# A change to a kernel

A Trainium2 kernel in raw Bass. Each change is traced through the code before it is run; then its result is given, and at the end why.

## The inputs

From the reference program:

~~~python
D_MODEL = 1024
BATCH = 1
SEQ = 1024
DEPTH = 1
DEC_BATCH = 8
DEC_SEQ = 1
PAST_LEN = 256
PAGE_SIZE = 128
SSM_INNER = 2 * D_MODEL
SSM_HEAD_DIM = 64
SSM_HEADS = SSM_INNER // SSM_HEAD_DIM
SSM_GROUPS = 4
SSM_STATE = 128
SSM_CONV = 4
SSM_CHUNK = 128
SSM_GN = SSM_GROUPS * SSM_STATE
SSM_CONV_DIM = SSM_INNER + 2 * SSM_GN
ATTN_HEAD_DIM = 64
ATTN_HEADS = D_MODEL // ATTN_HEAD_DIM
ATTN_KV_HEADS = 4
ATTN_WIDTH = ATTN_HEADS * ATTN_HEAD_DIM
IDX_HEADS = 4
IDX_DIM = 64
IDX_WEIGHT_SCALE = IDX_HEADS ** -0.5 * IDX_DIM ** -0.5
TOPK_MAX = 256
Q_BLOCK = 128
ROPE_THETA = 10000.0
FFN_HIDDEN = ((8 * D_MODEL + 3 * 256 - 1) // (3 * 256)) * 256
NORM_EPS = 1e-6
IN_SPLITS = (SSM_INNER, SSM_INNER, SSM_GN, SSM_GN, SSM_HEADS,
             ATTN_WIDTH, ATTN_KV_HEADS * ATTN_HEAD_DIM, ATTN_KV_HEADS * ATTN_HEAD_DIM,
             IDX_HEADS * IDX_DIM, IDX_DIM, IDX_HEADS, D_MODEL, D_MODEL)
IN_DIM = sum(IN_SPLITS)
kernel_name = 'ssd_dsa_gated_hybrid_step'
~~~

The reference program's inputs, by name, type and shape:

~~~text
x_prompt: float32 [1, 1024, 1024]
x_sample: float32 [8, 1, 1024]
cache_k: float32 [1, 20, 128, 4, 64]
cache_v: float32 [1, 20, 128, 4, 64]
cache_kidx: float32 [1, 20, 128, 64]
state_conv: float32 [1, 8, 3, 3072]
state_ssm: float32 [1, 8, 32, 64, 128]
page_table: int32 [8, 2]
c_prompt: float32 [1, 1024]
c_sample: float32 [8, 1024]
w_ada: float32 [1, 1024, 6144]
b_ada: float32 [1, 6144]
norm1_g: float32 [1, 1024]
w_in: float32 [1, 1024, 9060]
conv_w: float32 [1, 4, 3072]
conv_b: float32 [1, 3072]
dt_bias: float32 [1, 32]
a_log: float32 [1, 32]
d_skip: float32 [1, 32]
ssm_norm_g: float32 [1, 2048]
w_proj_ssm: float32 [1, 2048, 1024]
w_proj_attn: float32 [1, 1024, 1024]
w_out: float32 [1, 1024, 1024]
norm2_g: float32 [1, 1024]
w_ffn_in: float32 [1, 1024, 5632]
w_ffn_out: float32 [1, 2816, 1024]
final_g: float32 [1024]
~~~

## The kernel

This version passes the check below. Parts that the changes do not touch are left out, as marked.

~~~python
from contextlib import ExitStack
import concourse.bass as bass
from concourse import mybir
F32 = mybir.dt.float32
F32R = mybir.dt.float32r
I32 = mybir.dt.int32
BF16 = mybir.dt.bfloat16
ALU = mybir.AluOpType
ACT = mybir.ActivationFunctionType
AX = mybir.AxisListType
P = 128
D = 1024
SEQ, DEC = 1024, 8
NT = SEQ + DEC
TT = SEQ // P
KB = D // P
TC, CW = 3, NT // 3
EPS = 1e-6
INNER, HEADS, HD, GROUPS, NST, CONV = 2048, 32, 64, 4, 128, 4
GW = INNER // GROUPS
GH = HEADS // GROUPS
XBC = INNER + 2 * GROUPS * NST
AH, KVH = 16, 4
IH = 4
# ... lines 25 to 34 left out
ATT_SCALE = HD ** -0.5
# ... lines 36 to 38 left out
RING = 3
# ... lines 40 to 44 left out
    slabs, span = [], {}
# ... lines 46 to 72 left out
def ring_landed(K, n):
    return K.landed[n % RING], 16 * sum(len(K.slabs[m]) for m in range(n % RING, n + 1, RING))
# ... lines 75 to 78 left out
        for place, src in K.slabs[n]:
            eng.dma_start(place(K.ring[:, n % RING, :]), src).then_inc(K.landed[n % RING], 16)
def slab_of(K, n, k=KB):
    return K.ring[:, n % RING, :].rearrange("p (k n) -> p k n", k=k)
def modulation(K):
    nc, A, ps = K.nc, K.A, K.ps
# ... lines 85 to 196 left out
    nc, ps = K.nc, K.ps
# ... lines 198 to 203 left out
        stat = sb("stat", [P, 4, 9])
# ... lines 205 to 279 left out
    nc, A, ps = K.nc, K.A, K.ps
# ... lines 281 to 289 left out
        gemm, out_of_ps = K.sem("qkv_in_psum"), K.sem("qkv_rows")
# ... lines 291 to 310 left out
        units = [(s, src, w, dst, h) for s in range(n_slabs) for src, w, dst in turns(s) for h in range(2)]
# ... lines 312 to 438 left out
    nc, A, ps = K.nc, K.A, K.ps
# ... lines 440 to 447 left out
        gemm, sig_done, sig_out = K.sem("gate_sums"), K.sem("gate_sigmoids"), [K.store_sem(f"gate_out{i}") for i in range(2)]
# ... lines 449 to 452 left out
        units = [(i, h) for i in range(2, TT) for h in range(IH)]
# ... lines 454 to 553 left out
def attend(K, T):
    nc, ps = K.nc, K.ps
    with ExitStack() as ctx:
# ... lines 557 to 598 left out
            def turn(n):
                i = tile(n)
                pe.wait_ge(probs, n + 1)
                for q in range(turn_groups(n), turn_groups(n) + (1 if i < 4 else 2)):
                    e = seen["prob", q]
                    bank_free(pe, e)
                    b0 = 4 * (q - turn_groups(n))
                    for b in range(b0, min(b0 + 4, i + 1)):
                        mm = nc.tensor.transpose(ps[:, 4 + e % 2, P * (b - b0):P * (b - b0) + P],
                                                 prob[:, n % 2, P * b:P * b + P], K.ident[:])
                    mm.then_inc(t_ps, 1)
# ... lines 610 to 671 left out
        def _(act):
            e = 0
            def move(upto):
                nonlocal e
                while e < upto:
# ... lines 677 to 685 left out
                    else:
                        act.wait_ge(y_ps, q + 1)
                        half = q % 2
# ... lines 689 to 691 left out
            def exp(n):
# ... lines 693 to 696 left out
                nc.scalar.activation(prob[:, n % 2, 0:L], prob[:, n % 2, 0:L], ACT.Exp, bias=nbias[:, n % 2:n % 2 + 1],
                                     scale=ATT_SCALE, accum_out=total[:, n % 2:n % 2 + 1]).then_inc(probs, 1)
# ... lines 699 to 703 left out
def attend_samples(K, T):
    nc, A, ps = K.nc, K.A, K.ps
    KP = 2
    with ExitStack() as ctx:
# ... lines 708 to 723 left out
        stat = sb("sstat", [P, 4])
# ... lines 725 to 735 left out
        def _(sp):
# ... lines 737 to 740 left out
            for cache, dst, done in (("cache_kidx", ipage, i_in), ("cache_k", kpage, k_in), ("cache_v", vpage, v_in)):
                n_pool = A[cache].shape[1]
                for b in range(DEC):
                    for j in range(NPAGE):
                        at = sp.value_load(pages[0:1, NPAGE * b + j:NPAGE * b + j + 1], min_val=0, max_val=n_pool - 1)
                        src = A[cache][0, bass.ds(at, 1)]
                        src = src.rearrange("a t d -> (a t) d" if cache == "cache_kidx" else "a t g d -> (a t) (g d)")
# ... lines 748 to 752 left out
        def _(pe):
            tr, mm = nc.tensor.transpose, nc.tensor.matmul
# ... lines 755 to 816 left out
        def _(act):
# ... lines 818 to 831 left out
            nc.scalar.activation(sp_[:], sp_[:], ACT.Exp, bias=stat[:, 1:2], scale=ATT_SCALE,
                                 accum_out=stat[:, 2:3]).then_inc(exp_done, 1)
        @block.vector
        def _(dve):
# ... lines 836 to 842 left out
            for p in range(KP):
                src = T.q_s[:, 512 * p:512 * p + 512].rearrange("b (g r d) -> b r g d", g=2, r=gq)
# ... lines 845 to 889 left out
            for p in range(KP):
                for g in range(2):
                    for odd in range(2):
                        kv = 2 * p + g
                        src = ps[HD * g:HD * g + HD, 6 + p, 0:P].rearrange("p (b k a o) -> p k a o b", k=KVH, a=2, o=2)
                        c = v.tensor_copy(T.qT[HD * odd:HD * odd + HD, 2 * kv:2 * kv + 2, SEQ:NT], src[:, kv, :, odd, :])
            c.then_inc(y_done, 1)
def steps(K, S):
    nc, A, ps = K.nc, K.A, K.ps
    NC = TT * HEADS
    W = NC + DEC
    with ExitStack() as ctx:
# ... lines 902 to 906 left out
        spread = sb("spread", [HEADS, 17])
# ... lines 908 to 917 left out
        def _(act):
            nc.scalar.activation(a_row[:], K.heads_row[:, 1, :], ACT.Exp).then_inc(a_done, 1)
            nc.scalar.activation(a_col[:], K.heads_col[:, 1:2], ACT.Exp).then_inc(a_done, 1)
            act.wait_ge(arg_ready, 1)
            nc.scalar.activation(e[:], e[:], ACT.Exp).then_inc(exp_done, 1)
            act.wait_ge(sdec_arg, 1)
            nc.scalar.activation(spread[:, 0:DEC], spread[:, 0:DEC], ACT.Exp).then_inc(sdec, 1)
            act.wait_ge(sums, 1)
            for bank, dst in ((0, S.e_acs[:].rearrange("p c h -> p (c h)")), (1, d_end[:]),
                              (2, S.c_dec[:].rearrange("p c h -> p (c h)"))):
                nc.scalar.activation(dst, ps[:, bank, 0:NC], ACT.Exp).then_inc(decays, 1)
        @block.tensor
        def _(pe):
            pe.wait_ge(dta_done, 1)
            dta = S.dta[:].rearrange("p c h -> p (c h)")
            nc.tensor.matmul(ps[:, 0, 0:NC], K.le[:], dta, start=True, stop=True)
            nc.tensor.matmul(ps[:, 1, 0:NC], K.gt[:], dta, start=True, stop=True)
            nc.tensor.matmul(ps[:, 2, 0:NC], K.ones[:], dta, start=True, stop=True).then_inc(sums, 1)
# ... lines 936 to 942 left out
        def _(dve):
# ... lines 944 to 969 left out
            v.tensor_tensor(S.dta[:], dt3, a_row[:].unsqueeze(1).to_broadcast([P, TT, HEADS]), ALU.mult).then_inc(dta_done, 1)
# ... lines 971 to 973 left out
            v.tensor_scalar(spread[:, 0:DEC], u[0:HEADS, NC:W], a_col[:], None, ALU.mult).then_inc(sdec_arg, 1)
# ... lines 975 to 980 left out
            link(v.tensor_copy(S.hx[:].rearrange("p b s -> p (b s)"), ps[:, 3, 0:17 * 16]))
def ssm(K, hT, S):
    nc, A, ps = K.nc, K.A, K.ps
    first = K.span["g0"][0]
    FBS = 6
    PW = CONV - 1 + NT
    with ExitStack() as ctx:
# ... lines 988 to 990 left out
        posts = sb("post", [P, 2, FBS, SEQ])
        z = sb("z", [P, TT, GW])
        tail = sb("tail", [P, FBS, 11])
        tail_rows = sb("tail_rows", [11, FBS, P])
        st_rows = sb("st_rows", [DEC * 3, FBS, P])
        wg = sb("wg", [P, 5, FBS])
        cx, ct = sb("cx", [P, FBS, DEC]), sb("ct", [P, FBS, DEC])
        zs, xdt_s = sb("zs", [P, 4, DEC]), sb("xdt_s", [P, 4, DEC])
        bc_diag = sb("bc_diag", [P, 2, 4, P])
        stt = sb("stt", [P, 4, 4, NST])
# ... lines 1001 to 1005 left out
        seg = sb("seg", [P, GH, P])
        m = sb("m", [P, 2, GH, P])
        xt, xdt, xw, xd = sb("xt", [P, GW]), sb("xdt", [P, 2, GW]), sb("xw", [P, 2, GW]), sb("xd", [P, 2, GW])
        y, ysq2 = sb("ssm_y", [P, 2, GW]), sb("ssm_ysq", [P, GW])
        state = sb("state", [P, GW])
        yT = sb("ssm_yT", [P, 2, 4, P])
        stat = sb("ssm_stat", [P, 4, 2])
        fin = sb("fin", [P, 4, P])
        gemm, pre_done, conv_done, post_done = K.sem("xbc_sums"), K.sem("pre_done"), K.sem("conv_done"), K.sem("post_done")
        conv_step, tails = K.sem("conv_step"), K.sem("tails_kept")
        z_ps, z_done, zs_ps, zs_done = K.sem("z_sums"), K.sem("z_done"), K.sem("zs_sums"), K.sem("zs_done")
        st_in, st_used = K.store_sem("conv_state_in"), K.sem("conv_state_turned")
        rows_ps, rows_done, rows_out = K.sem("tail_rows_in_psum"), K.sem("tail_rows_done"), K.store_sem("tail_rows_stored")
        cs_sum, cs_done = K.sem("sample_conv_sum"), K.sem("sample_conv_done")
        diag, bc_ps, bc_used = K.sem("bc_diag_done"), K.sem("bc_in_psum"), K.sem("bc_used")
        s_in, s_dec, s_new, s_out = K.store_sem("states_in"), K.sem("states_decayed"), K.sem("states_new"), K.store_sem("states_stored")
        sstep, ysq_done, yss_ps, yroot, yrooted = (K.sem(n) for n in (
            "sample_ssm_step", "ysq_done", "ysq_summed", "yroot_arg", "yroot_done"))
        seg_in, seg_ps, m_exp, m_done = K.sem("seg_in"), K.sem("seg_in_psum"), K.sem("m_exp"), K.sem("m_done")
        bcb_ps, cb_done, xt_ps, xt_done = K.sem("cb_b_in_psum"), K.sem("cb_b_done"), K.sem("xt_in_psum"), K.sem("xt_done")
        xdt_done, xw_done, xd_done = K.sem("xdt_done"), K.sem("xw_done"), K.sem("xd_done")
        yd_ps, yo_ps, sp_ps = K.sem("ydiag_in_psum"), K.sem("yoff_in_psum"), K.sem("state_in_psum")
        yo_done, s_scaled, s_done, yd_done = K.sem("yoff_done"), K.sem("state_decayed"), K.sem("state_done"), K.sem("ydiag_done")
        ystep, ygated, ysquared, ymean, yroot2, ynormed = (K.sem(n) for n in (
            "y_step", "y_gated", "y_squared", "y_mean", "y_root", "y_normed"))
        yT_ps, yT_done, yT_out = K.sem("ssm_yT_in_psum"), K.sem("ssm_yT_done"), [K.store_sem(f"ssm_yT_stored{i}") for i in range(2)]
        fin_ps, fin_done, fin_out = K.sem("final_in_psum"), K.sem("final_done"), K.store_sem("final_stored")
        old_out = K.store_sem("old_conv_rows_stored")
        block = ctx.enter_context(nc.Block())
        here = [3, 3, 2, 2, 2, 2, 2, 2]
        before = [sum(here[:c]) for c in range(TT + 1)]
        blocks_at = [[f for f in range(FBS) if before[c] < 3 * f + 3 <= before[c + 1]] for c in range(TT)]
        def feature(g, f):
# ... lines 1039 to 1082 stand in the diff
                    for k in range(2):
                        v.tensor_tensor(bc_diag[:, k], K.ident[:].unsqueeze(1).to_broadcast([P, 4, P]),
                                        cx[:, 4 + k, 4 * q:4 * q + 4].unsqueeze(2).to_broadcast([P, 4, P]), ALU.mult)\
                            .then_inc(diag, 1)
                    pool.wait_ge(s_in, 16 * 4 * (h + 1))
                    for b in range(4):
                        d = v.tensor_tensor(stt[:, b], stt[:, b],
# ... lines 1090 to 1114 stand in the diff
                        pool.wait_ge(yd_done, 2 * (n - 1))
                    xh = xt[:].rearrange("p (h d) -> p h d", d=HD)
                    def per_head(vec):
                        return vec.unsqueeze(2).to_broadcast([P, GH, HD])
                    v.tensor_tensor(xw[:, c % 2].rearrange("p (h d) -> p h d", d=HD), xh,
# ... lines 1120 to 1125 stand in the diff
                store(g, TT - 1)
# ... lines 1127 to 1138 stand in the diff
            def unit(g, j):
                f, c, u = j // TC, j % TC, FBS * TC * g + j
                if j % (2 * TC) == 0:
                    pe.wait_ge(*ring_landed(K, slab(g, f // 2)))
                if u >= 2:
                    pe.wait_ge(pre_done, u - 1)
                w = slab_of(K, slab(g, f // 2))
                for k in range(KB):
                    a = mm(ps[:, 6 + u % 2, 0:CW], w[:, k, P * (f % 2):P * (f % 2) + P],
                           hT[:, k, CW * c:CW * c + CW], start=(k == 0), stop=(k == KB - 1))
                a.then_inc(gemm, 1)
            def front(g, c):
                n = TT * g + c
                post = posts[:, g % 2]
                cols = slice(P * c, P * c + P)
                if c == 0:
# ... lines 1155 to 1160 stand in the diff
                tr(ps[:, 0, P:2 * P], post[:, 4, cols], K.ident[:])
                mm(ps[:, 0, 0:P], post[:, 4, cols], post[:, 5, cols], start=True, stop=True).then_inc(bcb_ps, 1)
                if n:
                    pe.wait_ge(xt_done, n)
                    pe.wait_ge(xdt_done, n)
                for j in range(4):
                    t = tr(ps[:, 3, P * j:P * j + P], post[:, j, cols], K.ident[:])
                t.then_inc(xt_ps, 1)
                pe.wait_ge(seg_in, n + 1)
                if n:
                    pe.wait_ge(m_exp, n)
                for half in range(2):
                    s = mm(ps[:, 1 + half, :], K.gt[:], seg[:, 4 * half:4 * half + 4, :].rearrange("p h l -> p (h l)"),
                           start=True, stop=True)
                s.then_inc(seg_ps, 1)
            def back(g, c):
                n = TT * g + c
                post = posts[:, g % 2]
                cols = slice(P * c, P * c + P)
                pe.wait_ge(m_done, n + 1)
                pe.wait_ge(xdt_done, n + 1)
                if n:
                    pe.wait_ge(yd_done, 2 * n)
                for r in range(GH):
                    d = mm(ps[:, 5, HD * r:HD * r + HD], m[:, c % 2, r, :], xdt[:, c % 2, HD * r:HD * r + HD],
                           start=True, stop=True)
                d.then_inc(yd_ps, 1)
                if c:
                    pe.wait_ge(s_done, n)
                    if n > 1:
                        pe.wait_ge(yo_done, n - g - 1)
                    mm(ps[:, 4, :], post[:, 5, cols], state[:], start=True, stop=True).then_inc(yo_ps, 1)
                pe.wait_ge(xw_done, n + 1)
                pe.wait_ge(cb_done, 2 * n + 2)
                ahead = n + 2 if c + 1 < TT else n + 1
                pe.wait_ge(xt_done, ahead)
                pe.wait_ge(xdt_done, ahead)
                if c == TT - 1:
                    pe.wait_ge(s_done, n)
                mm(ps[:, 3, :], btok[:, c % 2, :], xw[:, c % 2, :], start=True, stop=True).then_inc(sp_ps, 1)
            def turn(g, c):
                n = TT * g + c
                pe.wait_ge(ynormed, n + 1)
                pe.wait_ge(cb_done, 2 * min(n + 3, TT * (g + 1)))
                if c == TT - 1:
                    pe.wait_ge(yT_done, n)
                for j in range(4):
                    t = tr(ps[:, 0, P * j:P * j + P], y[:, c % 2, P * j:P * j + P], K.ident[:])
# ... lines 1209 to 1261 stand in the diff
                a.then_inc(yss_ps, 1)
                pe.wait_ge(z_done, 16 * (g + 1))
                pe.wait_ge(zs_done, g + 1)
                pe.wait_ge(bc_used, 2 * (g + 1))
                pe.wait_ge(yroot, g + 1)
                front(g, 0)
                for c in range(TT):
                    if c + 1 < TT:
                        front(g, c + 1)
                    if g + 1 < GROUPS:
# ... lines 1272 to 1286 stand in the diff
            def silu(g, f):
                act.wait_ge(conv_done, FBS * g + f + 1)
                a.activation(posts[:, g % 2, f, :], posts[:, g % 2, f, :], ACT.Silu).then_inc(post_done, 1)
            def keep(g, j):
                f, c, u = j // TC, j % TC, FBS * TC * g + j
                act.wait_ge(gemm, u + 1)
                if c == 0 and FBS * g + f >= 2:
                    act.wait_ge(conv_done, FBS * g + f - 1)
                    act.wait_ge(tails, FBS * g + f - 1)
                a.copy(pre[:, f % 2, CONV - 1 + CW * c:CONV - 1 + CW * c + CW], ps[:, 6 + u % 2, 0:CW]).then_inc(pre_done, 1)
            for f in range(FBS):
                for c in range(TC):
                    keep(0, TC * f + c)
# ... lines 1300 to 1377 stand in the diff
            nconv, nss, ny = [0], [0], [0]
            def link(ins, sem, count):
                count[0] += 1
                ins.then_inc(sem, 1)
                dve.wait_ge(sem, count[0])
            nconv[0] = 1
            def convolve(g, f):
                b, post, src = feature(g, f), posts[:, g % 2, f, :], pre[:, f % 2, :]
                dve.wait_ge(pre_done, 18 * g + 3 * f + 3)
                if g == 0 and f == 0:
                    dve.wait_ge(conv_step, 1)
                if g and f == 0:
                    dve.wait_ge(rows_ps, g)
                v.tensor_copy(tail[:, f, :], src[:, SEQ:PW]).then_inc(tails, 1)
                link(v.tensor_scalar(post, src[:, 0:SEQ], K.vecs[:, b:b + 1], K.vecs[:, 96 + b:97 + b], ALU.mult, ALU.add),
                     conv_step, nconv)
                for i in range(1, CONV):
                    ins = v.scalar_tensor_tensor(post, src[:, i:i + SEQ], K.vecs[:, 24 * i + b:24 * i + b + 1], post,
                                                 ALU.mult, ALU.add)
                    if i < CONV - 1:
# ... lines 1398 to 1400 left out
            for f in range(FBS):
                convolve(0, f)
            for g in range(GROUPS):
                allv = K.vecs[:, 0:120].rearrange("p (i b) -> p i b", b=24)
# ... lines 1405 to 1407 left out
                dve.wait_ge(st_used, g + 1)
                dve.wait_ge(tails, FBS * (g + 1))
                if g:
                    dve.wait_ge(cs_done, g)
                def tap(i):
                    return wg[:, i, :].unsqueeze(2).to_broadcast([P, FBS, DEC])
                old = ps[:, 5, 0:24 * FBS].rearrange("p (f b j) -> p f b j", f=FBS, j=3)
                link(v.tensor_tensor(ct[:], tail[:, :, 3:11], tap(3), ALU.mult), sstep, nss)
                link(v.tensor_tensor(ct[:], ct[:], tap(4), ALU.add), sstep, nss)
                for i in range(3):
                    w8 = tmp[:, 0, 0, 0:FBS * DEC].rearrange("p (f b) -> p f b", f=FBS)
                    link(v.tensor_tensor(w8, old[:, :, :, i], tap(i), ALU.mult), sstep, nss)
                    ins = v.tensor_tensor(ct[:], ct[:], w8, ALU.add)
                    if i < 2:
                        link(ins, sstep, nss)
                    else:
                        ins.then_inc(cs_sum, 1)
                dve.wait_ge(cs_done, g + 1)
                hx = S.hx[:, 4 * g:4 * g + 4, :]
                link(v.tensor_tensor(xdt_s[:], cx[:, 0:4, :], hx[:, :, 8:16], ALU.mult), sstep, nss)
                for q in range(2):
                    h = 2 * g + q
                    dve.wait_ge(bc_ps, 2 * h + 2)
                    dve.wait_ge(s_dec, h + 1)
                    for b in range(0, 4, 2):
                        for i in (b, b + 1):
                            bb = ps[:, 6, P * i:P * i + P].unsqueeze(1).to_broadcast([P, 4, NST])
                            t = v.tensor_tensor(tmp[:, i % 2], bb,
                                                xdt_s[:, :, 4 * q + i].unsqueeze(2).to_broadcast([P, 4, NST]), ALU.mult)
# ... lines 1437 to 1440 left out
                    t.then_inc(s_new, 1)
                    dve.wait_ge(s_new, h + 1)
                    for b in range(0, 4, 2):
# ... lines 1444 to 1448 left out
                        else:
                            t.then_inc(bc_used, 1)
                            dve.wait_ge(bc_used, h + 1)
# ... lines 1452 to 1465 left out
                def heads(vec):
                    return vec.unsqueeze(2).to_broadcast([P, GH, HD])
                def front(c):
# ... lines 1469 to 1472 left out
                    v.tensor_tensor(cbm[:, c % 2, :], ps[:, 0, 0:P], K.le[:], ALU.mult).then_inc(cb_done, 1)
                    v.tensor_copy(btok[:, c % 2, :], ps[:, 0, P:2 * P]).then_inc(cb_done, 1)
                    dve.wait_ge(xt_ps, n + 1)
                    dve.wait_ge(xt_done, n + 1)
                    if n >= 2:
                        dve.wait_ge(yd_ps, n - 1)
                    v.tensor_tensor(xdt[:, c % 2, :].rearrange("p (h d) -> p h d", d=HD),
                                    ps[:, 3, :].rearrange("p (h d) -> p h d", d=HD),
                                    heads(S.dt[:, c, GH * g:GH * g + GH]), ALU.mult).then_inc(xdt_done, 1)
                    dve.wait_ge(m_exp, n + 1)
                    dve.wait_ge(cb_done, 2 * n + 2)
                    v.tensor_tensor(m[:, c % 2], m[:, c % 2], cbm[:, c % 2, :].unsqueeze(1).to_broadcast([P, GH, P]),
                                    ALU.mult).then_inc(m_done, 1)
                def back(c):
# ... lines 1487 to 1489 left out
                    dve.wait_ge(yd_ps, n + 1)
                    dve.wait_ge(xd_done, n + 1)
                    if n >= 2:
                        dve.wait_ge(yT_ps, n - 1)
                    v.tensor_tensor(yc, ps[:, 5, :], xd[:, c % 2, :], ALU.add).then_inc(yd_done, 2)
# ... lines 1495 to 1519 left out
                def scale(c):
# ... lines 1521 to 1534 left out
def second_slabs(A):
    slabs, span = [], {}
# ... lines 1537 to 1560 left out
        self.slabs, self.span = second_slabs(K.A)
# ... lines 1562 to 1564 left out
        self.landed = [kept("raw_slab_landed0"), kept("raw_slab_landed1")]
# ... lines 1566 to 1572 left out
        for at, src in parts:
# ... lines 1574 to 1602 left out
        mm = nc.tensor.matmul(out, al, bh, start=False, stop=(i == len(terms) - 1))
    return mm
def merge(K, W, merged):
    nc, A, ps = K.nc, K.A, K.ps
# ... lines 1607 to 1609 left out
    with ExitStack() as ctx:
# ... lines 1611 to 1618 left out
        gemm, freed, done = K.sem("m_sums"), K.sem("m_bank_free"), K.sem("m_done")
# ... lines 1620 to 1632 left out
        def _(act):
            def load(q):
# ... lines 1635 to 1638 left out
                src = A["s_ssm"][KB * s:KB * s + KB] if s < 2 else A["s_att"]
# ... lines 1640 to 1710 left out
def project_out(K, W, merged, source):
    nc, A, ps = K.nc, K.A, K.ps
    first = W.span["out"][0]
    with ExitStack() as ctx:
# ... lines 1715 to 1720 left out
        x_in, gate_in, gemm = K.sem("o_x_in"), K.sem("o_gate_in"), K.sem("o_sums")
# ... lines 1722 to 1781 left out
    nc, A, ps = K.nc, K.A, K.ps
    shift, scale = K.modT[:, 2, :, :], K.modT[:, 3, :, :]
# ... lines 1784 to 1789 left out
        stat = sb("stat", [P, 4, 9])
# ... lines 1791 to 1879 left out
    nc, A, ps = K.nc, K.A, K.ps
# ... lines 1881 to 1886 left out
        silu, prod = sb("f_silu", [P, 2, CW]), sb("f_prod", [P, 2, CW])
# ... lines 1888 to 1890 left out
        stat = sb("f_stat", [P, 4, 9])
# ... lines 1892 to 2006 left out
def program(nc, A):
    K = Chip()
    K.nc, K.A = nc, A
    K.slabs, K.span = weight_slabs(A)
    A["s_sig"] = nc.dram_tensor("s_sig", (2 * KB, P, NT), F32, kind="Internal").ap()
    A["s_att"] = nc.dram_tensor("s_att", (KB, P, NT), F32, kind="Internal").ap()
    A["s_ssm"] = nc.dram_tensor("s_ssm", (2 * KB, P, SEQ), F32, kind="Internal").ap()
    A["s_x1"] = nc.dram_tensor("s_x1", (NT, D), F32, kind="Internal").ap()
    A["s_gates"] = nc.dram_tensor("s_gates", (4, P, D), F32, kind="Internal").ap()
    with ExitStack() as ctx:
        def sb(name, shape, into=None):
            return (into or ctx).enter_context(nc.sbuf_tensor(name, shape, F32))
        K.lent = []
# ... lines 2020 to 2032 left out
        K.sem = lend
# ... lines 2034 to 2037 left out
        K.store_sem = stores.__getitem__
        K.ps = ctx.enter_context(nc.psum_tensor("ps", [P, 8, 512], F32))
        K.landed = [kept(f"slab_landed{i}") for i in range(RING)]
        K.ident_in, K.const_in = kept("ident_in"), kept("const_in")
        K.ident = sb("ident", [P, P])
        K.vecs = sb("vecs", [P, 152])
        K.modT = sb("modT", [P, 4, KB, 9])
        K.ysT = sb("ysT", [P, INNER // P, DEC])
# ... lines 2046 to 2048 left out
        with ExitStack() as first:
            K.ring = sb("ring", [P, RING, SLAB], first)
            K.le, K.gt, K.ones, K.diag_off = (sb(n, [P, P], first) for n in ("le", "gt", "ones", "diag_off"))
# ... lines 2052 to 2054 left out
            hT = sb("hT", [P, KB, NT], first)
            norm_stage(K, "n1", 0, hT, x_tile)
            with ExitStack() as att:
                T = Chip()
# ... lines 2059 to 2065 left out
                with ExitStack() as keys:
                    T.kT, T.kiT = sb("kT", [P, KVH, SEQ], keys), sb("kiT", [P, SEQ], keys)
                    T.qiT = sb("qiT", [P, 2, SEQ], keys)
                    T.bias = keys.enter_context(nc.sbuf_tensor("sel_bias", [P, BIAS_AT[TT]], BF16))
# ... lines 2070 to 2105 left out
    half = HD // 2
# ... lines 2107 to 2129 left out
    arrays, A = {}, {}
# ... lines 2131 to 2134 left out
        A[name] = nc.dram_tensor(f"in_{name}", a.shape, _mybir.dt.from_np(a.dtype), kind="ExternalInput").ap()
    for name, shape in _OUTS:
        A[name] = nc.dram_tensor(f"out_{name}", shape, F32, kind="ExternalOutput").ap()
# ... lines 2138 to 2140 left out
~~~

## The check

Each version is built for the chip and then run in the instruction-level simulator with its race detector on. The run must end, and the outputs must be finite and agree with the reference within bounds. A version can fail by a data race, a semaphore race, a deadlock, NaN or inf, wrong values, a read of memory that it has not written, or a refusal by the build. The simulator fills memory that was never written with NaN and refuses most reads of bytes that still belong to an earlier tile. The race detector takes semaphore waits and drains, with what follows from them, as order. Queue order serves between TensorE's matmuls and transposes, except in the row-tile case below; on another engine it does not order a compute instruction's write after an earlier compute instruction's read, whatever the distance. It also counts as data races, when nothing orders them, two engines on one PSUM bank and 32-partition quadrant, reads included; two matmuls from different row tiles of one tiling mode into one bank and quadrant; and two Pool instructions in which different Q7 cores both read or both write the same 16 partitions, the cores being counted from each operand's start partition. A wait on an engine's compute instruction covers its earlier compute instructions. Most reads of SBUF or PSUM bytes last written under another tensor's name are refused, padding included.

## Change 1, to the kernel above

~~~diff
--- before.py
+++ after.py
@@ -1039,44 +1039,75 @@
             return 4 * g + f if f < 4 else (16 + g if f == 4 else 20 + g)
         def slab(g, i):
             return first + 5 * g + i
+        def states(g, q, name):
+            heads = A[name][0, 4 * q:4 * q + 4, GH * g:GH * g + GH]
+            return heads.rearrange("b h p n -> b (h p) n").rearrange("b (k q) n -> q b k n", q=P)
         @block.sync
         def _(sp):
+            def load_slab(g, i):
+                n = slab(g, i) + RING
+                if n < len(K.slabs):
+                    sp.wait_ge(*((gemm, 18 * g + 6 * (i + 1)) if i < 3 else (zs_ps, 2 * g + i - 2)))
+                    for place, src in K.slabs[n]:
+                        sp.dma_start(place(K.ring[:, n % RING, :]), src).then_inc(K.landed[n % RING], 16)
+            def load_conv_rows(g):
+                for f in range(FBS):
+                    c = P * feature(g, f)
+                    sp.dma_start(st_rows[:, f, :], A["state_conv"][0, :, :, c:c + P].rearrange("b j c -> (b j) c"))\
+                        .then_inc(st_in, 16)
+            def load_states(h):
+                for b in range(4):
+                    sp.dma_start(stt[:, b], states(h // 2, h % 2, "state_ssm")[:, b]).then_inc(s_in, 16)
+            def exchange_states(h):
+                sp.wait_ge(s_new, h + 1)
+                for b in range(4):
+                    sp.dma_start(states(h // 2, h % 2, "ssm_sample")[:, b], stt[:, b]).then_inc(s_out, 16)
+                if h + 1 < 2 * GROUPS:
+                    sp.wait_ge(s_out, 16 * 4 * (h + 1))
+                    sp.wait_ge(bc_used, h + 1)
+                    load_states(h + 1)
+            sp.dma_start(A["conv_sample"][0, :, 0:2, :], A["state_conv"][0, :, 1:3, :]).then_inc(old_out, 16)
+            load_conv_rows(0)
+            load_states(0)
+            for i in range(3):
+                load_slab(0, i)
             for g in range(GROUPS):
-                for i in range(5):
-                    n = slab(g, i) + RING
-                    if n < len(K.slabs):
-                        if i < 3:
-                            sp.wait_ge(gemm, 18 * g + 6 * (i + 1))
-                        else:
-                            sp.wait_ge(zs_ps, 2 * g + i - 2)
-                        for place, src in K.slabs[n]:
-                            sp.dma_start(place(K.ring[:, n % RING, :]), src).then_inc(K.landed[n % RING], 16)
+                sp.wait_ge(rows_done, 2 * (g + 1))
+                for f in range(FBS):
+                    c = P * feature(g, f)
+                    sp.dma_start(A["conv_prompt"][0, 0, :, c:c + P], tail_rows[0:3, f, :]).then_inc(rows_out, 16)
+                    sp.dma_start(A["conv_sample"][0, :, 2, c:c + P], tail_rows[3:11, f, :]).then_inc(rows_out, 16)
+                if g + 1 < GROUPS:
+                    sp.wait_ge(st_used, g + 1)
+                    load_conv_rows(g + 1)
+                load_slab(g, 3)
+                exchange_states(2 * g)
+                load_slab(g, 4)
+                exchange_states(2 * g + 1)
+                if g + 1 < GROUPS:
+                    for i in range(3):
+                        load_slab(g + 1, i)
+            sp.wait_ge(s_out, 16 * 8 * GROUPS)
+            sp.wait_ge(rows_out, 16 * 2 * FBS * GROUPS)
+            sp.wait_ge(old_out, 16)
         @block.gpsimd
         def _(pool):
             v = nc.gpsimd
             v.memset(pre[:, :, 0:CONV - 1], 0.0).then_inc(conv_step, 1)
-            pool.dma_start(A["conv_sample"][0, :, 0:2, :], A["state_conv"][0, :, 1:3, :]).then_inc(old_out, 16)
-            def rows_in(g):
-                for f in range(FBS):
-                    c = P * feature(g, f)
-                    pool.dma_start(st_rows[:, f, :], A["state_conv"][0, :, :, c:c + P].rearrange("b j c -> (b j) c"))\
-                        .then_inc(st_in, 16)
-            def states(g, q, name):
-                heads = A[name][0, 4 * q:4 * q + 4, GH * g:GH * g + GH]
-                return heads.rearrange("b h p n -> b (h p) n").rearrange("b (k q) n -> q b k n", q=P)
             def store(g, c):
                 pool.wait_ge(yT_done, TT * g + c + 1)
                 pool.dma_start(A["s_ssm"].rearrange("k p n -> p k n")[:, 4 * g:4 * g + 4, P * c:P * c + P],
                                yT[:, c % 2]).then_inc(yT_out[c % 2], 16)
-            rows_in(0)
+            def segments(g, c):
+                n = TT * g + c
+                if n:
+                    pool.wait_ge(seg_ps, n)
+                v.tensor_tensor(seg[:], K.le[:].unsqueeze(1).to_broadcast([P, GH, P]),
+                                S.dta[:, c, GH * g:GH * g + GH].unsqueeze(2).to_broadcast([P, GH, P]), ALU.mult)\
+                    .then_inc(seg_in, 1)
             for g in range(GROUPS):
                 for q in range(2):
                     h = 2 * g + q
-                    if h:
-                        pool.wait_ge(s_out, 16 * 4 * h)
-                        pool.wait_ge(bc_used, h)
-                    for b in range(4):
-                        pool.dma_start(stt[:, b], states(g, q, "state_ssm")[:, b]).then_inc(s_in, 16)
                     pool.wait_ge(cs_done, g + 1)
                     if h:
                         pool.wait_ge(bc_ps, 2 * h)
@@ -1090,25 +1121,9 @@
                                             S.hx[:, 4 * g:4 * g + 4, 4 * q + b].unsqueeze(2).to_broadcast([P, 4, NST]),
                                             ALU.mult)
                     d.then_inc(s_dec, 1)
-                    if q == 0:
-                        pool.wait_ge(rows_done, 2 * (g + 1))
-                        for f in range(FBS):
-                            c = P * feature(g, f)
-                            pool.dma_start(A["conv_prompt"][0, 0, :, c:c + P], tail_rows[0:3, f, :]).then_inc(rows_out, 16)
-                            pool.dma_start(A["conv_sample"][0, :, 2, c:c + P], tail_rows[3:11, f, :]).then_inc(rows_out, 16)
-                        if g + 1 < GROUPS:
-                            pool.wait_ge(st_used, g + 1)
-                            rows_in(g + 1)
-                    pool.wait_ge(s_new, h + 1)
-                    for b in range(4):
-                        pool.dma_start(states(g, q, "ssm_sample")[:, b], stt[:, b]).then_inc(s_out, 16)
+                segments(g, 0)
                 for c in range(TT):
                     n = TT * g + c
-                    if n:
-                        pool.wait_ge(seg_ps, n)
-                    v.tensor_tensor(seg[:], K.le[:].unsqueeze(1).to_broadcast([P, GH, P]),
-                                    S.dta[:, c, GH * g:GH * g + GH].unsqueeze(2).to_broadcast([P, GH, P]), ALU.mult)\
-                        .then_inc(seg_in, 1)
                     pool.wait_ge(xt_done, n + 1)
                     if n >= 2:
                         pool.wait_ge(sp_ps, n - 1)
@@ -1120,6 +1135,8 @@
                                     per_head(S.ddt[:, c, GH * g:GH * g + GH]), ALU.mult).then_inc(xw_done, 1)
                     v.tensor_tensor(xd[:, c % 2].rearrange("p (h d) -> p h d", d=HD), xh,
                                     per_head(K.heads_row[:, 2, GH * g:GH * g + GH]), ALU.mult).then_inc(xd_done, 1)
+                    if c + 1 < TT:
+                        segments(g, c + 1)
                     if c >= 2:
                         store(g, c - 2)
                 store(g, TT - 2)
@@ -1127,12 +1144,9 @@
                 pool.wait_ge(fin_done, g + 1)
                 pool.dma_start(A["ssm_prompt"][0, 0].rearrange("h p n -> (h p) n")[GW * g:GW * g + GW]
                                .rearrange("(k q) n -> q k n", q=P), fin[:]).then_inc(fin_out, 16)
-            pool.wait_ge(s_out, 16 * 8 * GROUPS)
-            pool.wait_ge(rows_out, 16 * 2 * FBS * GROUPS)
             for i in range(2):
                 pool.wait_ge(yT_out[i], 8 * TT * GROUPS)
             pool.wait_ge(fin_out, 16 * GROUPS)
-            pool.wait_ge(old_out, 16)
         @block.tensor
         def _(pe):
             tr, mm = nc.tensor.transpose, nc.tensor.matmul
@@ -1155,6 +1169,9 @@
                     pe.wait_ge(post_done, FBS * (g + 1))
                 if n:
                     pe.wait_ge(cb_done, 2 * n)
+                if g and c == 0:
+                    pe.wait_ge(yT_done, n)
+                    pe.wait_ge(s_done, n)
                 if c >= 2:
                     pe.wait_ge(yT_done, n - 2)
                     pe.wait_ge(s_done, n - 1)
@@ -1209,53 +1226,67 @@
                 t.then_inc(yT_ps, 1)
             for j in range(FBS * TC):
                 unit(0, j)
+            def z_unit(g, u):
+                i, t, w = u // TT, u % TT, slab_of(K, slab(g, 3 + u // TT))
+                if t == 0:
+                    pe.wait_ge(*ring_landed(K, slab(g, 3 + i)))
+                if u + g >= 2:
+                    pe.wait_ge(z_done, 2 * TT * g + u - 1)
+                if g and u == 0:
+                    pe.wait_ge(m_exp, TT * g)
+                for k in range(KB):
+                    a = mm(ps[:, 1 + u % 2, 0:256], hT[:, k, P * t:P * t + P], w[:, k, :], start=(k == 0), stop=(k == KB - 1))
+                a.then_inc(z_ps, 1)
+            def z_samples(g, i):
+                w = slab_of(K, slab(g, 3 + i))
+                if g:
+                    pe.wait_ge(fin_done, g)
+                for fb in range(2):
+                    for k in range(KB):
+                        a = mm(ps[:, 4, DEC * (2 * i + fb):DEC * (2 * i + fb) + DEC], w[:, k, P * fb:P * fb + P],
+                               hT[:, k, SEQ:NT], start=(k == 0), stop=(k == KB - 1))
+                a.then_inc(zs_ps, 1)
+            def raw_rows(g):
+                pe.wait_ge(st_in, 16 * FBS * (g + 1))
+                if g:
+                    pe.wait_ge(yd_done, 2 * TT * g)
+                for f in range(FBS):
+                    t = tr(ps[:, 5, 24 * f:24 * f + 24], st_rows[:, f, :], K.ident[0:24, 0:24])
+                t.then_inc(st_used, 1)
+                pe.wait_ge(pre_done, 18 * (g + 1))
+                pe.wait_ge(tails, FBS * (g + 1))
+                for f in range(FBS):
+                    t = tr(ps[0:11, 6 + f // 3, P * (f % 3):P * (f % 3) + P], tail[:, f, :], K.ident[:])
+                t.then_inc(rows_ps, 1)
+            def spread(g, q):
+                h = 2 * g + q
+                pe.wait_ge(diag, 2 * h + 2)
+                if q == 0:
+                    pe.wait_ge(rows_done, 2 * (g + 1))
+                else:
+                    pe.wait_ge(bc_used, h)
+                for k in range(2):
+                    mm(ps[:, 6 + k, :], K.ones[:], bc_diag[:, k].rearrange("p b n -> p (b n)"),
+                       start=True, stop=True).then_inc(bc_ps, 1)
+            def final_state(g):
+                pe.wait_ge(s_done, TT * (g + 1))
+                for j in range(4):
+                    t = tr(ps[:, 4, P * j:P * j + P], state[:, P * j:P * j + P], K.ident[:])
+                t.then_inc(fin_ps, 1)
+            for j in range(FBS * TC):
+                unit(0, j)
             for g in range(GROUPS):
-                if g:
-                    pe.wait_ge(yT_done, TT * g)
-                    pe.wait_ge(s_done, TT * g)
-                    pe.wait_ge(fin_done, g)
-                for i in range(2):
-                    n = slab(g, 3 + i)
-                    pe.wait_ge(*ring_landed(K, n))
-                    w = slab_of(K, n)
-                    for t in range(TT):
-                        u = 16 * g + 8 * i + t
-                        if u >= 4:
-                            pe.wait_ge(z_done, u - 3)
-                        if g and i == 0 and t < 4:
-                            pe.wait_ge(m_exp, TT * g)
-                            pe.wait_ge(cb_done, 2 * TT * g)
-                            pe.wait_ge(xdt_done, TT * g)
-                        for k in range(KB):
-                            a = mm(ps[:, u % 4, 0:256], hT[:, k, P * t:P * t + P], w[:, k, :],
-                                   start=(k == 0), stop=(k == KB - 1))
-                        a.then_inc(z_ps, 1)
-                    if i == 0:
-                        pe.wait_ge(pre_done, 18 * (g + 1))
-                    for fb in range(2):
-                        for k in range(KB):
-                            a = mm(ps[:, 4, DEC * (2 * i + fb):DEC * (2 * i + fb) + DEC], w[:, k, P * fb:P * fb + P],
-                                   hT[:, k, SEQ:NT], start=(k == 0), stop=(k == KB - 1))
-                    a.then_inc(zs_ps, 1)
-                    if i == 0:
-                        pe.wait_ge(st_in, 16 * FBS * (g + 1))
-                        for f in range(FBS):
-                            t = tr(ps[:, 5, 24 * f:24 * f + 24], st_rows[:, f, :], K.ident[0:24, 0:24])
-                        t.then_inc(st_used, 1)
-                        pe.wait_ge(tails, FBS * (g + 1))
-                        for f in range(FBS):
-                            t = tr(ps[0:11, 6 + f // 3, P * (f % 3):P * (f % 3) + P], tail[:, f, :], K.ident[:])
-                        t.then_inc(rows_ps, 1)
-                for q in range(2):
-                    h = 2 * g + q
-                    pe.wait_ge(diag, 2 * h + 2)
-                    if q == 0:
-                        pe.wait_ge(rows_done, 2 * (g + 1))
-                    else:
-                        pe.wait_ge(bc_used, h)
-                    for k in range(2):
-                        mm(ps[:, 6 + k, :], K.ones[:], bc_diag[:, k].rearrange("p b n -> p (b n)"),
-                           start=True, stop=True).then_inc(bc_ps, 1)
+                for u in range(2 * TT):
+                    z_unit(g, u)
+                    if u == 0 and g:
+                        turn(g - 1, TT - 1)
+                        final_state(g - 1)
+                    if u == 1:
+                        raw_rows(g)
+                    if u in (4, 12):
+                        spread(g, u // TT)
+                    if u % TT == TT - 1:
+                        z_samples(g, u // TT)
                 pe.wait_ge(ysq_done, g + 1)
                 for j in range(4):
                     a = mm(ps[:, 5, 0:DEC], K.ones[:], ysq[:, j, :], start=(j == 0), stop=(j == 3))
@@ -1272,15 +1303,12 @@
                         for j in range(before[c], before[c + 1] - 1):
                             unit(g + 1, j)
                     back(g, c)
+                    if c:
+                        turn(g, c - 1)
                     if g + 1 < GROUPS:
                         unit(g + 1, before[c + 1] - 1)
-                    if c:
-                        turn(g, c - 1)
-                turn(g, TT - 1)
-                pe.wait_ge(s_done, TT * (g + 1))
-                for j in range(4):
-                    t = tr(ps[:, 4, P * j:P * j + P], state[:, P * j:P * j + P], K.ident[:])
-                t.then_inc(fin_ps, 1)
+            turn(GROUPS - 1, TT - 1)
+            final_state(GROUPS - 1)
         @block.scalar
         def _(act):
             a = nc.scalar
@@ -1300,78 +1328,83 @@
                 if f:
                     silu(0, f - 1)
             silu(0, FBS - 1)
+            def decay(g, c):
+                n = TT * g + c
+                act.wait_ge(xt_ps, n + 1)
+                if n:
+                    act.wait_ge(xd_done, n)
+                a.copy(xt[:], ps[:, 3, :]).then_inc(xt_done, 1)
+                act.wait_ge(seg_ps, n + 1)
+                if n >= 2:
+                    act.wait_ge(yd_ps, n - 1)
+                a.activation(m[:, c % 2].rearrange("p h l -> p (h l)"), ps[:, 1:3, :].rearrange("p a n -> p (a n)"),
+                             ACT.Exp).then_inc(m_exp, 1)
+            def norm(g, c):
+                n = TT * g + c
+                act.wait_ge(ygated, n + 1)
+                if n:
+                    act.wait_ge(ysquared, n)
+                a.activation(ysq2[:], y[:, c % 2, :], ACT.Square, accum_out=stat[:, 0, c % 2:c % 2 + 1])\
+                    .then_inc(ysquared, 1)
+                act.wait_ge(ymean, n + 1)
+                a.activation(stat[:, 2, c % 2:c % 2 + 1], stat[:, 1, c % 2:c % 2 + 1], ACT.Sqrt).then_inc(yroot2, 1)
+            def out(g, c):
+                n = TT * g + c
+                act.wait_ge(yT_ps, n + 1)
+                if n >= 2:
+                    act.wait_ge(yT_out[c % 2], 16 * (n // 2))
+                for j in range(4):
+                    k = 136 + 4 * g + j
+                    o = a.activation(yT[:, c % 2, j, :], ps[:, 0, P * j:P * j + P], ACT.Copy, scale=K.vecs[:, k:k + 1])
+                o.then_inc(yT_done, 1)
+            def keep_final(g):
+                act.wait_ge(fin_ps, g + 1)
+                if g:
+                    act.wait_ge(fin_out, 16 * g)
+                a.copy(fin[:].rearrange("p k n -> p (k n)"), ps[:, 4, :]).then_inc(fin_done, 1)
             for g in range(GROUPS):
-                def z_rows(i):
-                    for t in range(TT):
-                        u = 16 * g + 8 * i + t
-                        act.wait_ge(z_ps, u + 1)
-                        if g and i == 0 and t == 0:
-                            act.wait_ge(ygated, TT * g)
-                        a.activation(z[:, t, 256 * i:256 * i + 256], ps[:, u % 4, 0:256], ACT.Silu).then_inc(z_done, 1)
-                z_rows(0)
-                act.wait_ge(rows_ps, g + 1)
-                if g:
-                    act.wait_ge(rows_out, 16 * 2 * FBS * g)
-                for half in range(2):
-                    a.copy(tail_rows[:, 3 * half:3 * half + 3, :].rearrange("p f c -> p (f c)"),
-                           ps[0:11, 6 + half, 0:3 * P]).then_inc(rows_done, 1)
-                act.wait_ge(cs_sum, g + 1)
-                a.activation(cx[:], ct[:], ACT.Silu).then_inc(cs_done, 1)
-                z_rows(1)
+                for u in range(2 * TT):
+                    i, t = u // TT, u % TT
+                    act.wait_ge(z_ps, 2 * TT * g + u + 1)
+                    if g and u == 0:
+                        act.wait_ge(ygated, TT * g)
+                    a.activation(z[:, t, 256 * i:256 * i + 256], ps[:, 1 + u % 2, 0:256], ACT.Silu).then_inc(z_done, 1)
+                    if u == 0 and g:
+                        out(g - 1, TT - 1)
+                        keep_final(g - 1)
+                    if u == 1:
+                        act.wait_ge(rows_ps, g + 1)
+                        if g:
+                            act.wait_ge(rows_out, 16 * 2 * FBS * g)
+                        for half in range(2):
+                            a.copy(tail_rows[:, 3 * half:3 * half + 3, :].rearrange("p f c -> p (f c)"),
+                                   ps[0:11, 6 + half, 0:3 * P]).then_inc(rows_done, 1)
+                        act.wait_ge(cs_sum, g + 1)
+                        a.activation(cx[:], ct[:], ACT.Silu).then_inc(cs_done, 1)
                 act.wait_ge(zs_ps, 2 * g + 2)
                 a.activation(zs[:].rearrange("p b s -> p (b s)"), ps[:, 4, 0:4 * DEC], ACT.Silu).then_inc(zs_done, 1)
                 act.wait_ge(yroot, g + 1)
                 a.activation(yrs[:], yrs[:], ACT.Sqrt).then_inc(yrooted, 1)
-                def decay(c):
-                    n = TT * g + c
-                    act.wait_ge(xt_ps, n + 1)
-                    if n:
-                        act.wait_ge(xd_done, n)
-                    a.copy(xt[:], ps[:, 3, :]).then_inc(xt_done, 1)
-                    act.wait_ge(seg_ps, n + 1)
-                    if n >= 2:
-                        act.wait_ge(yd_ps, n - 1)
-                    a.activation(m[:, c % 2].rearrange("p h l -> p (h l)"), ps[:, 1:3, :].rearrange("p a n -> p (a n)"),
-                                 ACT.Exp).then_inc(m_exp, 1)
-                def norm(c):
-                    n = TT * g + c
-                    act.wait_ge(ygated, n + 1)
-                    if n:
-                        act.wait_ge(ysquared, n)
-                    a.activation(ysq2[:], y[:, c % 2, :], ACT.Square, accum_out=stat[:, 0, c % 2:c % 2 + 1])\
-                        .then_inc(ysquared, 1)
-                    act.wait_ge(ymean, n + 1)
-                    a.activation(stat[:, 2, c % 2:c % 2 + 1], stat[:, 1, c % 2:c % 2 + 1], ACT.Sqrt).then_inc(yroot2, 1)
-                def out(c):
-                    n = TT * g + c
-                    act.wait_ge(yT_ps, n + 1)
-                    if n >= 2:
-                        act.wait_ge(yT_out[c % 2], 16 * (n // 2))
-                    for j in range(4):
-                        k = 136 + 4 * g + j
-                        o = a.activation(yT[:, c % 2, j, :], ps[:, 0, P * j:P * j + P], ACT.Copy, scale=K.vecs[:, k:k + 1])
-                    o.then_inc(yT_done, 1)
-                decay(0)
+                decay(g, 0)
                 for c in range(TT):
                     if c + 1 < TT:
-                        decay(c + 1)
-                    if g + 1 < GROUPS:
-                        if c:
-                            for f in blocks_at[c - 1]:
-                                silu(g + 1, f)
-                        for j in range(before[c], before[c + 1]):
-                            keep(g + 1, j)
+                        decay(g, c + 1)
+                    units = list(range(before[c], before[c + 1])) if g + 1 < GROUPS else []
+                    if units and c:
+                        for f in blocks_at[c - 1]:
+                            silu(g + 1, f)
+                    for j in units[:-1]:
+                        keep(g + 1, j)
                     if c:
-                        out(c - 1)
-                    norm(c)
-                out(TT - 1)
+                        out(g, c - 1)
+                    for j in units[-1:]:
+                        keep(g + 1, j)
+                    norm(g, c)
                 if g + 1 < GROUPS:
                     for f in blocks_at[TT - 1]:
                         silu(g + 1, f)
-                act.wait_ge(fin_ps, g + 1)
-                if g:
-                    act.wait_ge(fin_out, 16 * g)
-                a.copy(fin[:].rearrange("p k n -> p (k n)"), ps[:, 4, :]).then_inc(fin_done, 1)
+            out(GROUPS - 1, TT - 1)
+            keep_final(GROUPS - 1)
         @block.vector
         def _(dve):
             v = nc.vector
~~~

### Trace

1. The diff in order.
 - Sync: gains `load_slab`, `load_conv_rows`, `load_states`, `exchange_states`. They and the sync body's other new DMAs touch `K.ring`, `st_rows`, `stt`, `tail_rows` outputs, and `st_in`, `s_in`, `s_out`, `rows_out`, `old_out`.
 - Pool: loses those DMAs. `segments(g, c)` moves to before the chunk loop and to the end of each chunk.
 - Pool tail: the `s_out`, `rows_out` and `old_out` waits move to sync.
 - PE `front`: new waits on `yT_done` and `s_done` at `g and c == 0`.
 - PE units: z work goes to banks 1 and 2, with helpers `z_samples`, `raw_rows`, `spread`, `final_state`. A `for j in range(FBS * TC): unit(0, j)` loop is added after the helpers.
 - PE chunks: `turn(g, c - 1)` goes before the last unit. The last turn and final state of a group move into the next group.
 - ACT: the matching reorder of `out`, `keep` and `keep_final`.

2. Sync queue, g=0. Can it block PE? `load_slab(0,0..2)` waits `gemm` 6, 12, 18 and fills slabs 3, 4, 5 relative to `first`. `load_slab(0,3)` waits `zs_ps` 1, posted after z unit 7. `exchange_states(0)` waits `s_new` 1, which needs `spread(0,0)` at u=4, whose `diag` 2 comes from Pool after `cs_done` 1. Pool's `s_in` 64 comes from `load_states(0)`, issued before any wait. At u=12 `spread(0,1)` needs `bc_used` 1 and `diag` 4; the second state load follows `s_out` 64. Slab (0,4) is relative index 4, loaded by `load_slab(0,1)`. There is no cycle here.

3. Reuse of `stt`: `load_states(h+1)` follows `s_out` 64(h+1) and `bc_used` h+1. For h=0 that is full completion of four stores, 16 each, plus the DVE reader's count. For h=7 no further load is issued, and the final wait is 16·8·4=512 = 8·64. `st_rows` is reloaded after `st_used` g+1. Both close. The `tail_rows` stores wait `rows_done` 2(g+1), and ACT's next write waits `rows_out` 192g, which equals 12 DMAs of 16 per group.

4. Pool segments: `seg` is rewritten only after `seg_ps` n. For n=0 there is no earlier reader. At n=8, `segments(1,0)` waits `seg_ps` 8, posted by `front(0,7)`. Count n+1 in `front` still matches one `seg_in` per chunk.

5. z banks: u=0 goes to bank 1, u=1 to bank 2, u=2 to bank 1 after `z_done` 1. For g=1, u=0 waits `z_done` 15, which covers group 0's u=14, the last in bank 1. It also waits `m_exp` 8, the last exp read of banks 1 and 2. For g=1, u=1 waits `z_done` 16. The last trip, u=15, waits 16g+14. Banks are covered.

6. Postponed turn: is bank 0 still safe at the group edge? `turn(g-1,7)` runs after z unit 0. `front(g,0)` writes bank 0 only after `yT_done` n, with n=8g, so `out(g-1,7)` has read it. Bank 4: `final_state(g-1)` waits `s_done` 8g, `z_samples(g, i)` waits `fin_done` g. Both are closed by those waits.

7. The units of group 0: does the added loop replace one? The context lines of that hunk, just after `t.then_inc(yT_ps, 1)`, read `for j in range(FBS * TC):` and `unit(0, j)`, with no minus sign. After `final_state` the same two lines stand with plus signs. Neither pair is inside a helper: both are at the indentation of `_(pe)`. The loop therefore runs twice, giving 36 matmul groups and `gemm` 36 before g=0.

8. First pass, last trips: u=16 writes bank 6 after `pre_done` 15; u=17 writes bank 7 after `pre_done` 16. ACT's `keep(0, 16)` reads bank 6 after `gemm` 17, and adds `pre_done` 17. Second pass, j=0: u=0, so the guard `if u >= 2` skips the wait, and `mm(ps[:, 6 + u % 2, 0:CW]` writes bank 6 on every quadrant. PE has observed only `pre_done` 16 by then, which covers copies 0 to 15. Nothing orders this write after copy 16's read of bank 6. Second pass u=1 likewise writes bank 7 without ordering against copy 17. The Trainium skill on PSUM says TensorE write against ScalarE read in one bank and quadrant is a collision. Later second-pass waits, `pre_done` u-1 up to 16, are already met and add nothing.

9. Does the ring slot protect the second pass? Sync's `load_slab(0,0)` waits only `gemm` 6, then DMAs slab 3 over the slot of slab 0. The second pass reads that slot as `w`, after a `ring_landed` wait on slab 0's count that was already met. The DMA may be writing while PE reads: a second unordered pair. Slots 1 and 2 follow with `gemm` 12 and 18.

10. Could the doubled `gemm` stop the kernel first? It only satisfies waits early: `keep(1, 0)` waits `gemm` 19, which is already past. That makes ACT's group 1 copies run before their real units, another pair of unordered accesses later. All `gemm` increments come from PE in its own order, so no rival increment meets a wait, and no wait asks for more than before.

11. Weighing: the bank 6 pair of step 8 exists on every schedule by lack of an ordering edge, and comes before any output is compared. The ring overwrite and the early group 1 copies follow. No shape or space change makes the build refuse. The forecast is a data race, reported at the repeated `unit(0, j)` pass against ACT's last copies or the slab DMA.

Verdict before the run: it fails with a data race (chance of passing: 3 in 100).

### Result

The version failed with a data race.

~~~text
RaceCondition: Single-core race (core 0)
READ(ring) without proper synchronization with prior op WRITE(ring) that updates slab_landed1 to 240, but this READ only waited on slab_landed1 >= 224. The prior op is SDMA packets on HWDGE queue of SP (qSPDynamicHW) engines 0,1,2,3,4,5,6,7,8,9,10,11,12,13,14,15 (#143 on engine 0).
Prior Instruction I-9820 :  SP DMACopy wait:S[xbc_sums]>=6 out=[dt.float32@ring_set+2048:[[6144, 128], [256, 8], [1, 256]]] in=[dt.float32@in_w_in_set:[[9060, 128], [1159680, 8], [1, 256]]] queue=qSPDynamicHW mode=Copy oob_is_err=True cce_op=AluOpType.bypass single_packet=False ant_dge_precooked=True  update:S[slab_landed1]+=16
Current Instruction I-10548 :  PE Matmult wait:S[slab_landed1]>=224 out=[dt.float32@ps_set+3072:[[4096, 128], [1, 344]]] in=[dt.float32@hT_set:[[8256, 128], [1, 344]], dt.float32@ring_set+2048:[[6144, 128], [1, 128]]] start_tensor_calc=True stop_tensor_calc=False tile_size=(128, 128) tile_position=(0, 0) 
~~~

## Trying a fix

Step 9 found this fault: the SP copy gated by `xbc_sums` 6 raises `slab_landed1` to 240, while PE's bank 6 read (`ps_set+3072`) waits 224. Step 7's repeated pass must go; removing the added copy suffices and keeps the original one.

~~~diff
--- before.py
+++ after.py
@@ -1274,6 +1274,4 @@
                     t = tr(ps[:, 4, P * j:P * j + P], state[:, P * j:P * j + P], K.ident[:])
                 t.then_inc(fin_ps, 1)
-            for j in range(FBS * TC):
-                unit(0, j)
             for g in range(GROUPS):
                 for u in range(2 * TT):
~~~

One pass leaves `gemm` at 18 before group 0's z work, so slab reloads and ACT's `keep(1, 0)` follow the proper units, and banks 6 and 7 lose the unguarded second writes. The z banks, postponed turn and moved DMAs have closing waits in the printed code. The remaining risk is a left-out vector order that needs the last unit before `turn`, or a store semaphore now raised from SP. A pass is likelier than not. Chance of passing: 83 in 100.

The patched version passed the check.

The run confirms that dropping the added pass ends the reported race, and that the moved DMAs and turns pass together; no hunk was tested alone, and the patched version was not run on a chip. The patch cures the fault and gives up nothing. The cause's "PE's bank 6 read (`ps_set+3072`)" is false: the matmul reads the ring and writes bank 6. The forecast guessed at a left-out vector order.

## Why change 1 failed

The deciding rule is in the code: `gemm` 6 licenses the refill of a slab's ring slot, so every read of that slab has to come before that count. Before the change one pass of `unit(0, j)` kept this.

A chip would be harmed. The Trainium skill's DMA page has only the full semaphore count say that a DMA's data has landed, so the repeated pass may read the old slab, the refill or a mixture of both. `keep(1, 0)`, whose `gemm` 19 that pass already meets, can then copy bank 6 before group 1's sums are complete in it.

The trace in hindsight. Step 7 decided it by reading the two context lines as a second copy, and step 9 gives the reported pair. Steps 8 and 11 put the bank 6 pair first, but the message names the ring read; both hang on the same PE instruction.

Step 5 is false: "For g=1, u=0 waits `z_done` 15". The guard `u + g >= 2` sees 1, so there is no such wait. The wait for `m_exp` 8 covers it, since ACT issues that exp after group 0's z copies.

Step 9's "Slots 1 and 2 follow" is false for ring slots: the first slab sits in slot 1, so slots 2 and 0 follow.

The patched version has neither the bank 6 fault nor the early group 1 copies, since both need the second pass.

To carry over. When a diff moves helpers around a loop, read the unmarked context lines as live code and check that each loop which consumes a ring and counts a semaphore runs as many times as the waits on that semaphore assume, here once.
